# A change to a kernel

A Trainium2 kernel in raw Bass for eight cores. Each change is traced through the code before it is run; then its result is given, and at the end why.

## The inputs

From the reference program:

~~~python
D_MODEL = 1024
BATCH = 1
SEQ = 512
DEPTH = 1
MEM_LEN = 256
EPS = 1e-6
M_HEADS = 4
M_INNER = 2 * D_MODEL
M_HD = M_INNER // M_HEADS
M_CONV = 4
M_CHUNK = 128
A_HEADS = 8
A_QK = D_MODEL // 16
A_V = 2 * A_QK
A_WIDTH = A_HEADS * A_V
Q_BLOCK = 128
X_HEADS = 4
X_HD = D_MODEL // X_HEADS
X_WIDTH = X_HEADS * X_HD
REL_BUCKETS = 32
REL_MAX_DIST = 128
D_FF = 2816
N_BRANCH = 3
IN_SIZES = [M_INNER, M_INNER, M_HEADS, M_HEADS,
            A_HEADS * 2 * A_QK, A_HEADS * 2 * A_QK, A_WIDTH,
            X_WIDTH, N_BRANCH * D_MODEL]
IN_WIDTH = sum(IN_SIZES)
IN_SPLITS = [int(s) for s in np.cumsum(IN_SIZES)[:-1]]
kernel_name = 'hybrid_mlstm_diffattn_xattn_block'
~~~

The reference program's inputs, by name, type and shape, before any split over the cores:

~~~text
x: float32 [1, 512, 1024]
mem: float32 [1, 256, 1024]
positions: int32 [512]
rel_bias: float32 [32, 8]
ffn1_norm: float32 [1, 1024]
ffn1_w_gu: float32 [1, 1024, 5632]
ffn1_w_down: float32 [1, 2816, 1024]
mix_norm: float32 [1, 1024]
mem_norm: float32 [1, 1024]
w_in: float32 [1, 1024, 11272]
b_if: float32 [1, 8]
b_gate: float32 [1, 3072]
m_conv_w: float32 [1, 4, 2048]
m_conv_b: float32 [1, 2048]
m_wq: float32 [1, 4, 512, 512]
m_wk: float32 [1, 4, 512, 512]
m_wv: float32 [1, 4, 512, 512]
m_head_norm: float32 [1, 2048]
a_lam_q1: float32 [1, 64]
a_lam_k1: float32 [1, 64]
a_lam_q2: float32 [1, 64]
a_lam_k2: float32 [1, 64]
a_head_norm: float32 [1, 1024]
w_mem_kv: float32 [1, 1024, 2048]
w_branch_m: float32 [1, 2048, 1024]
w_branch_a: float32 [1, 1024, 1024]
w_branch_x: float32 [1, 1024, 1024]
w_out: float32 [1, 1024, 1024]
ffn2_norm: float32 [1, 1024]
ffn2_w_gu: float32 [1, 1024, 5632]
ffn2_w_down: float32 [1, 2816, 1024]
final_norm: float32 [1024]
~~~

## The kernel

This version passes the check below. Parts that the changes do not touch are left out, as marked.

~~~python
from contextlib import ExitStack
import numpy as np
import concourse.bass as bass
from concourse import mybir
F32 = mybir.dt.float32
F32R = mybir.dt.float32r
BF16 = mybir.dt.bfloat16
I32 = mybir.dt.int32
ALU = mybir.AluOpType
ACT = mybir.ActivationFunctionType
AX = mybir.AxisListType
CORES = 8
P = 128
S = 512
Q = S // CORES
OWN = slice(S - Q, S)
D = 1024
KD = D // P
NT = S // P
F = 2816
KF = F // P
COLS = 256
EPS = 1e-6
KB = 1024
MEM = 256
MT = MEM // P
M_HEADS = 4
M_INNER = 2 * D
M_HD = M_INNER // M_HEADS
MK = M_HD // P
XM = M_HEADS * MK
A_HEADS = 8
A_QK = 64
X_HEADS = 4
X_HD = D // X_HEADS
BUCKETS = 32
LAM_INIT = 0.2
M_SCALE = M_HD ** -0.5
A_SCALE = A_QK ** -0.5
X_SCALE = X_HD ** -0.5
HIDE = -1e30
KEYS4 = S // 4
QSTEP = 16
BSTEPS = Q // QSTEP
HALF = D // 2
C_XM, C_O, C_IF = 0, M_INNER, 2 * M_INNER
C_QA = C_IF + 2 * M_HEADS
C_KA, C_VA, C_QX, C_G = C_QA + D, C_QA + 2 * D, C_QA + 3 * D, C_QA + 4 * D
F_ROW = 32
GU = F // COLS
PARTS = ((0, 4), (4, 8), (8, GU))
LAST = len(PARTS) - 1
AHEAD = 2
HI_SLOTS = 3
def fill_blocks(h):
    if h + 1 < M_HEADS:
        return ("xm", 2 * (h + 1)), ("xm", 2 * (h + 1) + 1)
    return (("va", 0), ("va", 1)) if h + 1 == M_HEADS else (("va", 2), ("va", 3))
def next_fill(h):
    return fill_blocks(h + 1)[0] if h + 1 < M_HEADS else ("va", 2)
def fill_shape(name):
    return name, ("w_xm" if name[0] == "xm" else "w_va"), name[1], KD, COLS, True
def side_blocks(h):
    if h < 3:
        return [(("g", h, c), "w_g", 4 * h + c, 2, D, False) for c in range(4)]
    return [(("qa", c), "w_qa", c, 2, D, False) for c in range(4)]
def weight_blocks():
    order = []
    def split(name, tensor, index, kts=KD, cols=COLS):
        order.append((name, tensor, index, kts, cols, True))
    def plain(name, tensor, index, kts, cols):
        order.append((name, tensor, index, kts, cols, False))
    split(("gate1", 0), "gu1", 0)
# ... lines 74 to 98 left out
        order.extend(side_blocks(h))
        order.append(fill_shape(f1))
    plain(("wv", M_HEADS - 1), "wv", M_HEADS - 1, MK, M_HD)
    for name in fill_blocks(M_HEADS):
        order.append(fill_shape(name))
    for c in range(4):
        split(("ka", c), "w_ka", c)
        for b in range(2):
            plain(("bm", 2 * c + b), "w_bm", 2 * c + b, 2, D)
    for name in ("bx", "ba", "out"):
        for c in range(4):
            plain((name, c), f"w_{name}", c, 2, D)
    for i in range(GU + 2):
        if i < GU:
            for kh in range(2):
                plain(("gu2", i, kh), "gu2", 2 * i + kh, 4, 2 * COLS)
# ... lines 115 to 117 left out
BLOCKS = weight_blocks()
NUMBER = {b[0]: n for n, b in enumerate(BLOCKS)}
SPLIT = [n for n, b in enumerate(BLOCKS) if b[5]]
SPLIT_NO = {n: i for i, n in enumerate(SPLIT)}
HALVED = [b[0] for b in BLOCKS if b[0][0] in ("down1", "xm", "va", "ka")]
HALF_NO = {name: i for i, name in enumerate(HALVED)}
SLOTS = ([(144 + 8 * i, None) for i in range(4)] + [(136, ("up1", 3))]
         + [(120, ("xm", 2)), (128, ("xm", 2))]
         + [(16 + 8 * i, ("ka", 3)) for i in range(4)] + [(176 + 8 * i, ("ka", 3)) for i in range(3)]
         + [(48, ("bx", 3)), (56, ("bx", 3))])
def ring():
    held = [-1 if gate is None else NUMBER[gate] for _, gate in SLOTS]
    loads = [0] * len(SLOTS)
    out = []
    for n in range(len(BLOCKS)):
        slot = min((s for s in range(len(SLOTS)) if held[s] < n), key=lambda s: held[s])
        loads[slot] += 1
        out.append((slot, loads[slot], held[slot]))
        held[slot] = n
    return out
RING = ring()
TURNS = ["qx"]
# ... lines 140 to 142 left out
TURN = {n: i for i, n in enumerate(TURNS)}
ROWS = [n for n in TURNS if n[0] != "y"]
ROW = {n: i for i, n in enumerate(ROWS)}
PAR = {}
# ... lines 147 to 151 left out
PAR_COLS = _col
C_IDENT, C_FOLD, C_MASK = 0, P, 2 * P
CONST_COLS = 2 * P + Q
def build(nc, t):
    with ExitStack() as ctx:
        build_in(nc, t, ctx)
def build_in(nc, t, ctx):
    def sem(name):
        return ctx.enter_context(nc.semaphore(name))
    base = -(-nc.sbuf_base // 64) * 64
    def at(name, kb, shape, dtype=F32):
        return nc.alloc_sbuf_tensor_at(name, shape, dtype, offset=base + int(kb * KB))
    xT = at("xT", 0, [P, KD, S])
    h_hl = at("h_hl", 16, [P, 2, KD, S], F32R)
# ... lines 166 to 205 left out
    g_sig = at("g_sig", 0, [P, 3, HALF])
    ym = at("ym", 6, [P, XM, Q])
    q_x = at("q_x", 10, [P, KD, Q])
    yx = at("yx", 12, [P, KD, Q])
# ... lines 210 to 229 left out
    pv_f = at("pv_f", 103, [P, MK, Q])
    qa_bd = at("qa_bd", 104, [P, A_HEADS, P])
    o_f = at("o_f", 108, [P, COLS])
    y_t = at("y_t", 109, [P, COLS])
    junk = at("junk", 110, [P, COLS], BF16)
    va = at("va", 48, [P, NT, D])
    bias_sb = [at(f"bias_sb{i}", 64.0625 + 2 * i, [P, S]) for i in range(4)]
    probs = [at(f"probs{i}", 72.125 + 2 * i, [P, S]) for i in range(2)]
    a_T = [at(f"a_T{i}", 76.125 + i, [P, NT, Q]) for i in range(2)]
    a_mix = [at(f"a_mix{i}", 78.125 + 0.25 * i, [P, Q]) for i in range(2)]
    ka = [at(f"ka{i}", 80.125 + 2 * i, [P, S]) for i in range(4)]
    o_sq = at("o_sq", 88.125, [P, A_HEADS, Q])
    ya = at("ya", 90.125, [P, A_HEADS, Q])
    merged = at("merged", 96, [P, HALF])
    m_t = at("m_t", 98, [P, HALF])
    mg = at("mg", 100, [P, KD, Q])
    n_f = at("n_f", 102, [P, KD, Q])
    act2_T = at("act2_T", 104, [P, KF, Q])
    gs2 = [at(f"gs2_{i}", 109.5 + 0.5 * i, [P, P]) for i in range(2)]
    act2 = [at(f"act2_{i}", 110.5 + 0.5 * i, [P, P]) for i in range(2)]
    fin_gain = at("fin_gain", 92.125, [P, HALF])
    y_out = at("y_out", 88.125, [P, HALF])
    w_raw = [at(f"w_raw{i}", kb, [P, 2048]) for i, (kb, _) in enumerate(SLOTS)]
    w_lo = [at(f"w_lo{i}", kb, [P, 2048], F32R) for i, (kb, _) in enumerate(SLOTS)]
    w_hi = [at(f"w_hi{i}", 176 + 8 * i, [P, 2048], F32R) for i in range(HI_SLOTS)]
    ident = cst[:, C_IDENT:C_IDENT + P]
    fold = cst[:, C_FOLD:C_FOLD + P]
    stack = cst[:, C_FOLD:C_FOLD + Q]
    mask = cst[:, C_MASK:C_MASK + Q]
    bias_dram = nc.dram_tensor("bias_dram", [A_HEADS * 4, Q, KEYS4], F32, kind="Internal").ap()
    pair = [ctx.enter_context(nc.psum_tensor(f"pair{i}", [P, 2, S], F32)) for i in range(4)]
    def bank(b):
        return pair[b // 2][:, b % 2, :]
    def turned(b, tiles=MK):
        return bank(b)[:, 0:tiles * Q].rearrange("p (k q) -> p k q", q=Q)
    def pcol(name, k=0, n=1):
        return par[:, PAR[name][0] + k:PAR[name][0] + k + n]
    def half_rows(half):
        return slice(half * Q, (half + 1) * Q)
    def quarter(n):
        return slice(n * COLS, (n + 1) * COLS)
    raw_loaded = [sem(f"raw_loaded{i}") for i in range(len(SLOTS))]
    hi_made, lo_made, block_done, half_done = sem("hi_made"), sem("lo_made"), sem("block_done"), sem("half_done")
# ... lines 273 to 297 left out
    zeros_made, va_made, ka_made = sem("zeros_made"), sem("va_made"), sem("ka_made")
    a_scored, a_shifted, a_exp, a_mixed = sem("a_scored"), sem("a_shifted"), sem("a_exp"), sem("a_mixed")
    a_turned, a_T_made, a_out = sem("a_turned"), sem("a_T_made"), sem("a_out")
    a_sq_made, a_summed, a_r_made, ya_made = sem("a_sq_made"), sem("a_summed"), sem("a_r_made"), sem("ya_made")
    x_scored, x_max, x_exp, x_mixed = sem("x_scored"), sem("x_max"), sem("x_exp"), sem("x_mixed")
    x_turned, x_T_made, x_out, yx_made = sem("x_turned"), sem("x_T_made"), sem("x_out"), sem("yx_made")
# ... lines 304 to 311 left out
    def done(engine, name):
        engine.wait_ge(block_done, NUMBER[name] + 1)
    def tile_done(engine, name, j):
        if j == 0:
            engine.wait_ge(half_done, HALF_NO[name] + 1)
        else:
            done(engine, name)
    @block.sync
    def _(sp):
        for g in range(4):
            sp.dma_start(xT[:, 2 * g:2 * g + 2, :], t["xT"][:, 2 * g:2 * g + 2, :]).then_inc(x_loaded[g], 16)
        for n, (name, tensor, index, kts, cols, _) in enumerate(BLOCKS):
            slot, _, old = RING[n]
            if old >= 0:
                sp.wait_ge(block_done, old + 1)
            sp.dma_start(w_raw[slot][:, 0:kts * cols].rearrange("p (k c) -> p k c", c=cols), t[tensor][index])\
                .then_inc(raw_loaded[slot], 16)
        out_rows = t["out"].rearrange("q (j h c) -> h q j c", h=2, c=P)
        sp.wait_ge(out_made, 1)
# ... lines 331 to 335 left out
    def _(pool):
        pool.dma_start(pos_i[:, :], t["pos"]).then_inc(pos_loaded, 16)
        pool.dma_start(rb[:, :], t["rb"]).then_inc(pos_loaded, 16)
        pool.memset(ones[:, :], 1.0).then_inc(consts_made, 1)
        pool.memset(eps_c[:, :], EPS).then_inc(consts_made, 1)
        pool.memset(lamc[0:A_QK, :], 1.0).then_inc(consts_made, 1)
        pool.wait_ge(h_ready, KD)
        pool.dma_start(mem_f[:, :, :], t["memT"]).then_inc(mem_loaded, 16)
        for i in range(BSTEPS):
            pool.wait_ge(bias_made, i + 1)
            for j in range(4):
                pool.dma_start(bias_dram[:, i * QSTEP + 4 * j:i * QSTEP + 4 * j + 4, :],
                               bias_out[j * 32:(j + 1) * 32, :].rearrange("p (q c) -> p q c", q=4))\
                    .then_inc(bias_stored, 16)
        pool.wait_ge(bias_stored, 64 * BSTEPS)
        pool.wait_ge(xo_made, 1)
        pool.wait_ge(h_ready, 2 * KD)
        pool.wait_ge(h_own_made, 1)
        for half in range(2):
            pool.dma_start(g_sig[half_rows(half), :, :].rearrange("q b c -> q (b c)"),
                           t["b_gate"][half:half + 1, :].to_broadcast([Q, 3 * HALF])).then_inc(bg_loaded, 16)
        pool.memset(qa_bd[:, :, :], 0.0).then_inc(zeros_made, 1)
        pool.wait_ge(pv_ready, M_HEADS)
        for e in range(A_HEADS):
            if e >= 4:
                pool.wait_ge(a_shifted, e - 3)
            for half in range(2):
                pool.dma_start(bias_sb[e % 4][half_rows(half), :].rearrange("q (k c) -> q k c", k=4),
                               bias_dram[4 * e:4 * e + 4, :, :].rearrange("k q c -> q k c"))\
                    .then_inc(bias_loaded[e % 4], 16)
        pool.wait_ge(x_turned, 1)
        for half in range(2):
            pool.dma_start(fin_gain[half_rows(half), :], t["fin_gain"][half:half + 1, :].to_broadcast([Q, HALF]))\
                .then_inc(fin_loaded, 16)
        pool.wait_ge(fin_loaded, 32)
        pool.wait_ge(bg_loaded, 32)
    @block.scalar
    def _(act):
        a = nc.scalar
        chain = [0]
        def link(ins):
            chain[0] += 1
            ins.then_inc(chain_a, 1)
            act.wait_ge(chain_a, chain[0])
        def hi(n):
            kts, cols = BLOCKS[n][3:5]
            slot, loads, _ = RING[n]
            i = SPLIT_NO[n]
            act.wait_ge(raw_loaded[slot], 16 * loads)
            if i >= HI_SLOTS:
                act.wait_ge(block_done, SPLIT[i - HI_SLOTS] + 1)
            a.activation(w_hi[i % HI_SLOTS][:, 0:kts * cols], w_raw[slot][:, 0:kts * cols], ACT.Copy)\
                .then_inc(hi_made, 1)
        def ahead(name):
            hi(SPLIT[SPLIT_NO[NUMBER[name]] + AHEAD])
        def hi_of(name):
            hi(NUMBER[name])
        def ln_table():
            link(a.activation(smalls[:, 49:50], eps_c[:, 0:1], ACT.Ln))
        def rsqrt_mean(ready, count, out, ln, src, n, made):
            ln_table()
            act.wait_ge(ready, count)
            link(a.activation(ln, src, ACT.Ln, bias=eps_c[:, 0:1], scale=1.0 / n))
            a.activation(out, ln, ACT.Exp, scale=-0.5).then_inc(made, 1)
# ... lines 400 to 403 left out
        for g in range(4):
            act.wait_ge(x_loaded[g], 16)
            a.activation(sq[:, 2 * g:2 * g + 2, :], xT[:, 2 * g:2 * g + 2, :], ACT.Square).then_inc(sq_made, 1)
        hi(0)
        rsqrt_mean(sum_ready, 1, rinv[:, :], lnv[:, :], bank(4), D, r_made)
        for k in range(KD):
            act.wait_ge(h_f_made, k + 1)
            a.activation(h_hl[:, 0, k, :], act_f[:, k % 2, :], ACT.Copy).then_inc(h_hi_made, 1)
        hi(1)
        def bias_step(i):
            act.wait_ge(bias_summed, i + 1)
            if i:
                act.wait_ge(bias_stored, 64 * i)
            a.activation(bias_out[:, :], bank(7), ACT.Identity, bias=rb_base).then_inc(bias_made, 1)
        def mem_kv(c):
            done(act, ("mem", c))
            src = bank(c % 2).rearrange("p (j n) -> p j n", j=2)
            if c < 4:
                dst = k_x[:, 2 * c:2 * c + 2, :]
            else:
                dst = v_x[:, :, (c - 4) * COLS:(c - 3) * COLS]
            a.activation(dst, src, ACT.Copy).then_inc(mem_kv_made, 1)
        def gate_act(i):
            done(act, ("gate1", i))
            if i:
                act.wait_ge(act_made, i)
            a.activation(gate_s[:, :, :], pair[0][:, :, :], ACT.Silu).then_inc(gate_made, 1)
        ahead(("gate1", 0))
        gate_act(0)
        for p, (lo, hi_) in enumerate(PARTS):
            for i in range(lo, hi_):
# ... lines 435 to 442 left out
                if i == 1:
                    act.wait_ge(mem_loaded, 16)
                    a.activation(mem_sq[:, :, :], mem_f[:, :, :], ACT.Square).then_inc(mem_sq_made, 1)
                if i == 2:
                    rsqrt_mean(mem_summed, 1, rinv[:, 0:MEM], lnv[:, 0:MEM], bank(5)[:, 0:MEM], D, mem_r_made)
# ... lines 448 to 479 left out
        def rows(name, src):
            i = ROW[name]
            if i >= 2:
                act.wait_ge(tok_turned, TURN[ROWS[i - 2]] + 1)
            a.activation(tok[i % 2][:, 0:src.shape[1]], src, ACT.Copy).then_inc(tok_made, 1)
        def tap3(x):
            h, e = divmod(x, MK)
            act.wait_ge(xm_made, x + 1)
            a.activation(xc[h % 2][:, e, :], xm_f[h % 2][:, e, 3:3 + S], ACT.Identity, bias=pcol("m_conv_b", x),
                         scale=pcol("m_conv_w", 16 * 3 + x)).then_inc(tap_made, 1)
        def silu(x):
            h, e = divmod(x, MK)
            act.wait_ge(conv_made, x + 1)
            a.activation(xc[h % 2][:, e, :], xc[h % 2][:, e, :], ACT.Silu).then_inc(silu_made, 1)
        def va_copy(c, j):
            tile_done(act, ("va", c), j)
            a.activation(va[:, 2 * j:2 * j + 2, c * COLS:(c + 1) * COLS],
                         bank(j).rearrange("p (s n) -> p s n", s=2), ACT.Copy).then_inc(va_made, 1)
        def token_major(h, st):
            act.wait_ge(xt_turned, NT * h + st + 1)
            a.activation(xm_tok[:, st, :], bank(2), ACT.Copy).then_inc(xt_made, 1)
# ... lines 501 to 533 left out
        def head_sq(h):
            done(act, ("wv", h))
            act.wait_ge(den_made, h + 1)
            a.activation(junk[:, :], bank(3)[:, 0:COLS], ACT.Square, scale=smalls[:, 36:37],
                         accum_out=smalls[:, 40:41]).then_inc(y_sq_made, 1)
        def head_rms(h):
            act.wait_ge(y_folded, h + 1)
            link(a.activation(smalls[:, 41:42], bank(7)[:, 386:387], ACT.Ln, bias=eps_c[:, 0:1], scale=1.0 / M_HD))
            a.activation(smalls[:, 42:43], smalls[:, 41:42], ACT.Exp, scale=-0.5).then_inc(rms_made, 1)
        for h in range(M_HEADS):
# ... lines 544 to 546 left out
            def after_tile(f, j):
                if more:
                    tap3(x0 + 2 * f + j)
                else:
                    va_copy(f, j)
# ... lines 552 to 573 left out
            if h < 3:
                act.wait_ge(g_added, h + 1)
                a.activation(g_sig[:, h, :], g_sig[:, h, :], ACT.Sigmoid).then_inc(g_sig_made, 1)
            else:
                done(act, ("qa", 3))
# ... lines 579 to 585 left out
            if more:
                silu(x0 + 3)
        def ka_copy(e):
            tile_done(act, ("ka", e // 2), e % 2)
            if e >= 4:
                act.wait_ge(a_scored, e - 3)
            a.activation(ka[e % 4][:, :], bank(e % 2), ACT.Copy).then_inc(ka_made, 1)
        def exps(e):
            act.wait_ge(a_shifted, e + 1)
            a.activation(probs[e % 2][:, :], probs[e % 2][:, :], ACT.Exp, bias=smalls[:, 8 + e % 2:9 + e % 2],
                         scale=A_SCALE, accum_out=smalls[:, 10 + e % 2:11 + e % 2]).then_inc(a_exp, 1)
        def a_copy(e):
            act.wait_ge(a_turned, e + 1)
            a.activation(a_T[e % 2][:, :, :], turned(6 + e % 2), ACT.Copy).then_inc(a_T_made, 1)
        def a_square(n):
            act.wait_ge(a_out, 4 * n + 4)
            a.activation(o_sq[:, 4 * n:4 * n + 4, :].rearrange("p h q -> p (h q)"), bank(2 - n)[:, 0:COLS], ACT.Square)\
                .then_inc(a_sq_made, 1)
        def a_rms(n):
            flat = o_sq[:, 4 * n:4 * n + 4, :].rearrange("p h q -> p (h q)")
            act.wait_ge(a_summed, n + 1)
            link(a.activation(flat, bank(4 + 2 * n)[:, 0:COLS], ACT.Ln, bias=eps_c[:, 0:1], scale=1.0 / P))
            a.activation(flat, flat, ACT.Exp, scale=-0.5).then_inc(a_r_made, 1)
# ... lines 609 to 613 left out
        hi_of(("ka", 0))
        va_copy(3, 0)
        va_copy(3, 1)
        hi_of(("ka", 1))
        ka_copy(0)
        ka_copy(1)
        exps(0)
        exps(1)
        hi_of(("ka", 2))
        ka_copy(2)
        ka_copy(3)
        a_copy(0)
        a_copy(1)
        hi_of(("ka", 3))
        exps(2)
        exps(3)
        ka_copy(4)
        a_copy(2)
        a_copy(3)
        ka_copy(5)
# ... lines 634 to 647 left out
        def mg_copy(n):
            act.wait_ge(mg_turned, n + 1)
            a.activation(mg[:, 4 * n:4 * n + 4, :], turned(6 + n), ACT.Copy).then_inc(mg_made, 1)
        def rms(first, out, made):
            for n in range(2):
                act.wait_ge(x2_made, first + n + 1)
                a.activation(m_t[:, quarter(n)], xo[:, quarter(n)], ACT.Square,
                             accum_out=smalls[:, 43 + n:44 + n]).then_inc(x2_sq_made, 1)
            ln_table()
            act.wait_ge(x2_folded, first // 2 + 1)
            link(a.activation(smalls[:, 45:46], bank(7)[:, 386:387], ACT.Ln, bias=eps_c[:, 0:1], scale=1.0 / D))
            a.activation(out, smalls[:, 45:46], ACT.Exp, scale=-0.5).then_inc(made, 1)
# ... lines 660 to 663 left out
        def act2_copy(i):
            act.wait_ge(act2_turned, i + 1)
            a.activation(act2_T[:, 2 * i:2 * i + 2, :], turned(2 + i % 2, 2), ACT.Copy).then_inc(act2_ready, 1)
        for i in range(GU + 1):
            if i < GU:
# ... lines 669 to 677 left out
    def _(dve):
        v = nc.vector
        chain = [0]
        def link(ins):
            chain[0] += 1
            ins.then_inc(chain_d, 1)
            dve.wait_ge(chain_d, chain[0])
        def lo(n):
            kts, cols = BLOCKS[n][3:5]
            slot, i = RING[n][0], SPLIT_NO[n]
            dve.wait_ge(hi_made, i + 1)
            w = slice(0, kts * cols)
            v.tensor_tensor(w_lo[slot][:, w], w_raw[slot][:, w], w_hi[i % HI_SLOTS][:, w].bitcast(F32), ALU.subtract)\
                .then_inc(lo_made, 1)
        def ahead(name):
            lo(SPLIT[SPLIT_NO[NUMBER[name]] + AHEAD])
        def lo_of(name):
            lo(NUMBER[name])
        def cols_bc(cols, tiles):
            return cols.unsqueeze(2).to_broadcast([P, tiles, Q])
        def positions():
# ... lines 699 to 732 left out
        def bias_step(i):
            if i >= 2:
                dve.wait_ge(bias_summed, i - 1)
            v.tensor_tensor(past[i % 2][:, :, :],
                            pq_s[:, i * QSTEP:(i + 1) * QSTEP].unsqueeze(2).to_broadcast([P, QSTEP, KEYS4]),
                            pk_s[:, :].unsqueeze(1).to_broadcast([P, QSTEP, KEYS4]), ALU.is_ge).then_inc(past_made, 1)
        def norm_all(gain, ready, k0, k1, base):
            def h_f(k):
                if k - k0 >= 2:
                    dve.wait_ge(ready, base + k - 1)
                elif k == k0 and base + k0:
                    dve.wait_ge(*((ready, base + k0) if k0 else (act_ready, GU)))
                v.scalar_tensor_tensor(out=act_f[:, k % 2, :], in0=xT[:, k, :], scalar=pcol(gain, k), in1=rinv[:, :],
                                       op0=ALU.mult, op1=ALU.mult).then_inc(h_f_made, 1)
# ... lines 747 to 809 left out
        def xm_copy(x):
            h, e = divmod(x, MK)
            tile_done(dve, ("xm", x // 2), x % 2)
            v.tensor_tensor(xm_f[h % 2][:, e, 3:3 + S], bank(x % 2), valid[:, :], ALU.mult).then_inc(xm_made, 1)
        def taps(x):
            h, e = divmod(x, MK)
            dve.wait_ge(tap_made, x + 1)
            for tap in range(3):
                ins = v.scalar_tensor_tensor(out=xc[h % 2][:, e, :], in0=xm_f[h % 2][:, e, tap:tap + S],
                                             scalar=pcol("m_conv_w", 16 * tap + x), in1=xc[h % 2][:, e, :],
                                             op0=ALU.mult, op1=ALU.add)
                if tap < 2:
                    link(ins)
            ins.then_inc(conv_made, 1)
        def turned_copy(name, dst, b=7, tiles=MK):
            dve.wait_ge(tok_turned, TURN[name] + 1)
            v.tensor_copy(dst, turned(b, tiles)).then_inc(fm_made, 1)
# ... lines 827 to 830 left out
        link(v.scalar_tensor_tensor(out=g_a[:, :], in0=g_f[:, :], scalar=0.0, in1=g_a[:, :], op0=ALU.min,
                                    op1=ALU.subtract))
# ... lines 833 to 880 left out
        def pv_copy(h):
            dve.wait_ge(pv_ready, h + 1)
            v.tensor_copy(pv_f[:, :, :], bank(6)[:, COLS:].rearrange("p (s q) -> p s q", q=Q)).then_inc(pv_made, 1)
            den, d = bank(7)[:, 384:385], smalls[:, 38:39]
            link(v.scalar_tensor_tensor(out=d, in0=den, scalar=-1.0, in1=em_c[:, h:h + 1], op0=ALU.mult, op1=ALU.max))
            link(v.tensor_tensor(d, den, d, ALU.max))
            v.reciprocal(smalls[:, 36:37], d).then_inc(den_made, 1)
        def y_tok(h):
            dve.wait_ge(o_made, h + 1)
            dve.wait_ge(rms_made, h + 1)
            rr = smalls[:, 37:38]
            link(v.tensor_tensor(rr, smalls[:, 36:37], smalls[:, 42:43], ALU.mult))
            v.scalar_tensor_tensor(out=y_t[:, :], in0=bank(3)[:, 0:COLS], scalar=rr, in1=o_f[:, :], op0=ALU.mult,
                                   op1=ALU.mult).then_inc(y_tok_made, 1)
        def y_m(h):
            dve.wait_ge(tok_turned, TURN[f"y{h}"] + 1)
            v.tensor_tensor(ym[:, MK * h:MK * (h + 1), :], turned(7), cols_bc(pcol("m_head_norm", MK * h, MK), MK),
                            ALU.mult).then_inc(fm_made, 1)
        for h in range(M_HEADS):
# ... lines 900 to 917 left out
            if h < 3:
                if h == 0:
                    dve.wait_ge(bg_loaded, 32)
                done(dve, ("g", h, 3))
                v.tensor_tensor(g_sig[:, h, :], bank(4), g_sig[:, h, :], ALU.add).then_inc(g_added, 1)
            lo_of(next_fill(h))
            if more:
# ... lines 925 to 934 left out
        def shift(e):
            dve.wait_ge(a_scored, e + 1)
            dve.wait_ge(bias_loaded[e % 4], 32 * (e // 4 + 1))
            if e >= 2:
                dve.wait_ge(a_turned, e - 1)
            top = smalls[:, 12 + e % 2:13 + e % 2]
            link(v.tensor_tensor_reduce(probs[e % 2][:, :], bank(4 + e % 2), bias_sb[e % 4][:, :], 1.0, HIDE * 10,
                                        ALU.add, ALU.max, top))
            v.tensor_scalar(smalls[:, 8 + e % 2:9 + e % 2], top, -A_SCALE, None, ALU.mult).then_inc(a_shifted, 1)
        def mix(e):
            dve.wait_ge(a_exp, e + 1)
            r = smalls[:, 14 + e % 2:15 + e % 2]
            link(v.reciprocal(r, smalls[:, 10 + e % 2:11 + e % 2]))
            link(v.tensor_tensor(r, r, lamc[:, :], ALU.mult))
            v.tensor_scalar(a_mix[e % 2][:, :], stack, r, None, ALU.mult).then_inc(a_mixed, 1)
        def a_norm(n):
            r = slice(4 * n, 4 * n + 4)
            dve.wait_ge(a_r_made, n + 1)
            link(v.tensor_tensor(ya[:, r, :], turned(2 - n), o_sq[:, r, :], ALU.mult))
            v.tensor_tensor(ya[:, r, :], ya[:, r, :], cols_bc(par[:, PAR_COLS + 4 * n:PAR_COLS + 4 * n + 4], 4),
                            ALU.mult).then_inc(ya_made, 1)
        pv_copy(M_HEADS - 1)
        lo_of(("va", 3))
        y_tok(M_HEADS - 1)
        lo_of(("ka", 0))
# ... lines 960 to 984 left out
            mix(e)
        dve.wait_ge(g_sig_made, 3)
        done(dve, ("bm", 7))
        v.tensor_tensor(merged[:, :], bank(3), g_sig[:, 0, :], ALU.mult).then_inc(bm_used, 1)
        a_norm(0)
        done(dve, ("bx", 3))
        link(v.tensor_tensor(m_t[:, :], bank(0), g_sig[:, 2, :], ALU.mult))
        dve.wait_ge(bm_used, 1)
        v.tensor_tensor(merged[:, :], merged[:, :], m_t[:, :], ALU.add).then_inc(bx_used, 1)
        a_norm(1)
        done(dve, ("ba", 3))
        dve.wait_ge(bx_used, 1)
        for n in range(2):
            c = quarter(n)
            link(v.tensor_tensor(m_t[:, c], bank(5)[:, c], g_sig[:, 1, c], ALU.mult))
            v.tensor_tensor(merged[:, c], merged[:, c], m_t[:, c], ALU.add).then_inc(merged_made, 1)
        done(dve, ("out", 3))
        for n in range(2):
# ... lines 1003 to 1027 left out
    def _(pe):
        mm = nc.tensor.matmul
        def take(name):
            n = NUMBER[name]
            kts, cols = BLOCKS[n][3:5]
            slot, i = RING[n][0], SPLIT_NO[n]
            pe.wait_ge(lo_made, i + 1)
            return (w_hi[i % HI_SLOTS][:, 0:kts * cols].rearrange("p (k c) -> p k c", c=cols),
                    w_lo[slot][:, 0:kts * cols].rearrange("p (k c) -> p k c", c=cols))
        def product(out, wh, wl, xh, xl, first, last):
            mm(out, wh, xh, start=first, stop=False)
            mm(out, wh, xl, start=False, stop=False)
            return mm(out, wl, xh, start=False, stop=last)
        def own(name, out, x, k0=0, first=True, last=True):
            n = NUMBER[name]
            kts, cols = BLOCKS[n][3:5]
            slot, loads, _ = RING[n]
            pe.wait_ge(raw_loaded[slot], 16 * loads)
            w = w_raw[slot][:, 0:kts * cols].rearrange("p (k h c) -> p k h c", k=kts, h=2)
            for k in range(kts):
                for half in range(2):
                    ins = mm(out[half_rows(half), :], x(k0 + k), w[:, k, half, :], start=first and k == 0,
                             stop=last and k == kts - 1, tile_position=(0, half * Q))
            ins.then_inc(block_done, 1)
        def h_tile(k):
            return h_own[:, k, :]
        def turn(name):
            n = TURN[name]
            if name[0] == "y":
                pe.wait_ge(y_tok_made, int(name[1]) + 1)
                src = y_t
            else:
                pe.wait_ge(tok_made, ROW[name] + 1)
                src = tok[ROW[name] % 2]
            if n:
                pe.wait_ge(fm_made, n)
            for j in range(4 if name in ("qx", "qa") else 2):
                ins = nc.tensor.transpose(bank(7)[:, j * P:(j + 1) * P], src[:, j * P:(j + 1) * P], ident)
            ins.then_inc(tok_turned, 1)
        def all_tokens(name, outs, x_hl, ready=None):
            wh, wl = take(name)
            kts = BLOCKS[NUMBER[name]][3]
            for k in range(kts):
                if ready:
                    pe.wait_ge(ready[0], ready[1] + k + 1)
                for j, out in enumerate(outs):
                    c = slice(j * P, (j + 1) * P)
                    ins = product(out, wh[:, k, c], wl[:, k, c], x_hl[:, 0, k, :], x_hl[:, 1, k, :], k == 0,
                                  k == kts - 1)
            ins.then_inc(block_done, 1)
        def tile_of(name, j, out, x_hl):
            wh, wl = take(name)
            kts = BLOCKS[NUMBER[name]][3]
            c = slice(j * P, (j + 1) * P)
            for k in range(kts):
                ins = product(out, wh[:, k, c], wl[:, k, c], x_hl[:, 0, k, :], x_hl[:, 1, k, :], k == 0, k == kts - 1)
            ins.then_inc(block_done if j else half_done, 1)
        def mem_block(c):
            if c < 2:
# ... lines 1087 to 1111 left out
        def bias_step(i):
            pe.wait_ge(past_made, i + 1)
            if i:
                pe.wait_ge(bias_made, i)
            for j in range(4):
                for part in range(3):
                    ins = mm(bank(7)[j * 32:(j + 1) * 32, :], step_b[part][:, :],
                             past[i % 2][:, 4 * j:4 * j + 4, :].rearrange("p q c -> p (q c)"), start=part == 0,
                             stop=part == 2, tile_position=(0, 32 * j))
            ins.then_inc(bias_summed, 1)
        def gate_block(i):
            if i:
                pe.wait_ge(gate_made, i)
            all_tokens(("gate1", i), [pair[0][:, j, :] for j in range(2)], h_hl, (h_ready, 0) if i == 0 else None)
        def mix_sum(m):
            if m == 0:
                pe.wait_ge(act_made, GU)
            pe.wait_ge(mix_sq_made, m + 1)
            mm(bank(2), ones[:, :], sqb[m % 2][:, :], start=m == 0, stop=m == KD - 1).then_inc(mix_summed, 1)
# ... lines 1131 to 1170 left out
        def xm_tile(x):
            if x < 2:
                pe.wait_ge(mem_kv_made, 8)
            else:
                pe.wait_ge(xm_made, x - 1)
            tile_of(("xm", x // 2), x % 2, bank(x % 2), h_hl)
        def va_tile(c, j):
            if c:
                pe.wait_ge(va_made, 2 * (c - 1) + j + 1)
            else:
                pe.wait_ge(xm_made, XM - 1 + j)
            wh, wl = take(("va", c))
            for st in (2 * j, 2 * j + 1):
                out = bank(j)[:, st % 2 * COLS:(st % 2 + 1) * COLS]
                r = slice(st * P, (st + 1) * P)
                for k in range(KD):
                    ins = product(out, h_hl[:, 0, k, r], h_hl[:, 1, k, r], wh[:, k, :], wl[:, k, :], k == 0, k == KD - 1)
            ins.then_inc(block_done if j else half_done, 1)
# ... lines 1189 to 1237 left out
        def token_major(h, st):
            n = NT * h + st
            if n:
                pe.wait_ge(xt_made, n)
            for e in range(MK):
                ins = nc.tensor.transpose(bank(2)[:, e * P:(e + 1) * P],
                                          xm_f[h % 2][:, e, 3 + st * P:3 + (st + 1) * P], ident)
            ins.then_inc(xt_turned, 1)
        def head_num(h):
            if h == 0:
                pe.wait_ge(yx_made, 1)
            pe.wait_ge(pv_made, h + 1)
            own(("wv", h), bank(3)[:, 0:COLS], lambda k: pv_f[:, k, :])
        def head_fold(h):
            pe.wait_ge(y_sq_made, h + 1)
            mm(bank(7)[:, 386:387], fold, smalls[:, 40:41], start=True, stop=True).then_inc(y_folded, 1)
        for h in range(M_HEADS):
            def fill_tile(f, j):
                if h + 1 < M_HEADS:
                    xm_tile(MK * (h + 1) + 2 * f + j)
                else:
                    va_tile(f, j)
# ... lines 1260 to 1295 left out
            pe.wait_ge(sw_made, h + 1)
            pe.wait_ge(xt_made, NT * (h + 1))
            for e in range(MK):
                for st in range(NT):
# ... lines 1300 to 1302 left out
                for st in range(NT):
                    ins = mm(bank(7)[half_rows(half), 384:385], s_w[:, st, :], ones[:, 0:1], start=st == 0,
                             stop=st == NT - 1, tile_position=(0, half * Q))
            ins.then_inc(pv_ready, 1)
        def ka_tile(e):
            c, j = divmod(e, 2)
            if c:
                pe.wait_ge(ka_made, e - 1)
            else:
                pe.wait_ge(va_made, 7 + j)
            tile_of(("ka", c), j, bank(j), h_hl)
        def scores(e):
            pe.wait_ge(ka_made, e + 1)
            if e >= 2:
                pe.wait_ge(a_shifted, e - 1)
            mm(bank(4 + e % 2), qa_bd[:, e, :], ka[e % 4][:, :], start=True, stop=True).then_inc(a_scored, 1)
        def mixed(e):
            pe.wait_ge(a_mixed, e + 1)
            if e >= 2:
                pe.wait_ge(a_T_made, e - 1)
            for k in range(NT):
                ins = mm(bank(6 + e % 2)[:, k * Q:(k + 1) * Q], probs[e % 2][:, k * P:(k + 1) * P], a_mix[e % 2][:, :],
                         start=True, stop=True)
            ins.then_inc(a_turned, 1)
        def head_out(e):
            pe.wait_ge(a_T_made, e + 1)
            for k in range(NT):
                ins = mm(bank(2 - e // 4)[:, e % 4 * Q:(e % 4 + 1) * Q], va[:, k, e * P:(e + 1) * P], a_T[e % 2][:, k, :], start=k == 0,
                         stop=k == NT - 1)
            ins.then_inc(a_out, 1)
        def head_sum(n):
            pe.wait_ge(a_sq_made, n + 1)
            mm(bank(4 + 2 * n)[:, 0:COLS], ones[:, :], o_sq[:, 4 * n:4 * n + 4, :].rearrange("p h q -> p (h q)"),
               start=True, stop=True).then_inc(a_summed, 1)
        def bm_block(m):
            own(("bm", m), bank(3), lambda k: ym[:, k, :], 2 * m, m == 0, m == 7)
        def bx_block(c):
            own(("bx", c), bank(0), lambda k: yx[:, k, :], 2 * c, c == 0, c == 3)
        va_tile(2, 0)
        head_num(M_HEADS - 1)
        va_tile(2, 1)
        head_fold(M_HEADS - 1)
        va_tile(3, 0)
        turn(f"y{M_HEADS - 1}")
        va_tile(3, 1)
        turn("qa")
        ka_tile(0)
        ka_tile(1)
        bm_block(0)
        bm_block(1)
        pe.wait_ge(fm_made, TURN["qa"] + 1)
        scores(0)
        scores(1)
        ka_tile(2)
        ka_tile(3)
        mixed(0)
        mixed(1)
        scores(2)
        scores(3)
        bm_block(2)
        bm_block(3)
        head_out(0)
        head_out(1)
        ka_tile(4)
        mixed(2)
        mixed(3)
        ka_tile(5)
        scores(4)
        scores(5)
        bm_block(4)
        bm_block(5)
        head_out(2)
        head_out(3)
        ka_tile(6)
        mixed(4)
        mixed(5)
        ka_tile(7)
        scores(6)
        scores(7)
        bm_block(6)
        bm_block(7)
        pe.wait_ge(ka_made, 8)
        head_out(4)
        head_out(5)
        bx_block(0)
        bx_block(1)
        mixed(6)
        mixed(7)
        pe.wait_ge(a_shifted, A_HEADS)
        head_sum(0)
        bx_block(2)
        head_out(6)
        head_out(7)
        bx_block(3)
        head_sum(1)
        for c in range(4):
            if c % 2 == 0:
                pe.wait_ge(ya_made, c // 2 + 1)
            own(("ba", c), bank(5), lambda k: ya[:, k, :], 2 * c, c == 0, c == 3)
        def turn_rows(b, src, n):
            for j in range(2):
                c = n * COLS + j * P
                ins = nc.tensor.transpose(bank(b)[:, j * P:(j + 1) * P], src[:, c:c + P], ident)
            return ins
        for n in range(2):
            pe.wait_ge(merged_made, n + 1)
            turn_rows(6 + n, merged, n).then_inc(mg_turned, 1)
        for c in range(4):
            if c % 2 == 0:
# ... lines 1412 to 1416 left out
        def fold_x(first):
            pe.wait_ge(x2_sq_made, first + 2)
            for n in range(2):
                ins = mm(bank(7)[:, 386:387], fold, smalls[:, 43 + n:44 + n], start=n == 0, stop=n == 1)
            ins.then_inc(x2_folded, 1)
        def turn_act(i):
            pe.wait_ge(act2_made, i + 1)
            if i >= 2:
                pe.wait_ge(act2_ready, i - 1)
            nc.tensor.transpose(bank(2 + i % 2)[:, 0:P], act2[i % 2][:, :], ident).then_inc(act2_turned, 1)
# ... lines 1427 to 1441 left out
        fold_x(2)
def column_blocks(w, cols):
    rows, n = w.shape
    return np.ascontiguousarray(w.reshape(rows // P, P, n // cols, cols).transpose(2, 1, 0, 3))
def halved(w):
    rows, n = w.shape
    return w.reshape(rows, n // (2 * P), 2, P).transpose(0, 2, 1, 3).reshape(rows, n)
def own_blocks(w, kts):
    rows, n = w.shape
    return np.ascontiguousarray(w.reshape(-1, kts, P, n).transpose(0, 2, 1, 3))
def head_blocks(w):
    return np.concatenate([own_blocks(halved(x), MK) for x in w])
def feature_major(a):
    return np.ascontiguousarray(a.T.reshape(-1, P, a.shape[0]).transpose(1, 0, 2))
def bucket_starts():
    n = np.arange(1, 256)
    large = 16 + (np.log(np.maximum(n, 1) / np.float32(16)) / np.log(128 / 16) * 16).astype(np.int32)
    bucket = np.where(n < 16, n, np.minimum(large, BUCKETS - 1))
    first = [0.5] + [float(n[np.argmax(bucket >= b)]) for b in range(1, BUCKETS)]
    return np.tile(np.array(first, np.float32), 4).reshape(P, 1)
def constants():
    slot, q = np.arange(P)[:, None], np.arange(Q)[None, :]
    eye, own = np.eye(P, dtype=np.float32), np.eye(Q, dtype=np.float32)
    hidden = np.where(slot <= P - Q + q, 0.0, HIDE).astype(np.float32)
    return np.concatenate([eye, np.tile(own, (2, 2)), hidden], axis=1)
def layer_arrays(a):
# ... lines 1468 to 1499 left out
    before = np.concatenate([rb[0:1], rb[:-1]])
    first = np.tile(np.repeat(rb[0], 4), 4).reshape(P, 1)
    out["rb"] = np.concatenate([np.tile(rb, (4, 1)), np.tile(before, (4, 1)), first, bucket_starts()], axis=1)
    return {n: np.ascontiguousarray(x) for n, x in out.items()}
def core_arrays(a, core):
    def rotated(x):
        return np.roll(x, -Q * (core + 1), axis=0)
    valid = (np.arange(S) >= S - Q * (core + 1)).astype(np.float32)
    return {"xT": feature_major(rotated(a["x"])), "pos": rotated(a["positions"]).reshape(1, S),
            "valid": np.ascontiguousarray(np.tile(valid, (P, 1)))}
def kernel(**inputs):
# ... lines 1511 to 1520 left out
    t = {name: nc.dram_tensor(f"in_{name}", x.shape, _mybir.dt.from_np(x.dtype), kind="ExternalInput").ap()
         for name, x in maps[0].items()}
    t["out"] = nc.dram_tensor("out", (Q, D), F32, kind="ExternalOutput").ap()
# ... lines 1524 to 1528 left out
~~~

## The check

Each version is built for the chip and then run in the instruction-level simulator with its race detector on. The run must end, and the outputs must be finite and agree with the reference within bounds. A version can fail by a data race, a semaphore race, a deadlock, NaN or inf, wrong values, a read of memory that it has not written, or a refusal by the build. The simulator fills memory that was never written with NaN and refuses most reads of bytes that still belong to an earlier tile. The race detector takes semaphore waits and drains, with what follows from them, as order. Queue order serves between TensorE's matmuls and transposes, except in the row-tile case below; on another engine it does not order a compute instruction's write after an earlier compute instruction's read, whatever the distance. It also counts as data races, when nothing orders them, two engines on one PSUM bank and 32-partition quadrant, reads included; two matmuls from different row tiles of one tiling mode into one bank and quadrant; and two Pool instructions in which different Q7 cores both read or both write the same 16 partitions, the cores being counted from each operand's start partition. A wait on an engine's compute instruction covers its earlier compute instructions. Most reads of SBUF or PSUM bytes last written under another tensor's name are refused, padding included.

## Change 1, to the kernel above

~~~diff
--- before.py
+++ after.py
@@ -51,7 +51,7 @@
 PARTS = ((0, 4), (4, 8), (8, GU))
 LAST = len(PARTS) - 1
 AHEAD = 2
-HI_SLOTS = 3
+HI_SLOTS, HI_LATER = 3, 2
 def fill_blocks(h):
     if h + 1 < M_HEADS:
         return ("xm", 2 * (h + 1)), ("xm", 2 * (h + 1) + 1)
@@ -102,10 +102,13 @@
     for name in fill_blocks(M_HEADS):
         order.append(fill_shape(name))
     for c in range(4):
+        plain(("bm", 2 * c), "w_bm", 2 * c, 2, D)
         split(("ka", c), "w_ka", c)
-        for b in range(2):
-            plain(("bm", 2 * c + b), "w_bm", 2 * c + b, 2, D)
-    for name in ("bx", "ba", "out"):
+        plain(("bm", 2 * c + 1), "w_bm", 2 * c + 1, 2, D)
+        if c:
+            plain(("bx", c - 1), "w_bx", c - 1, 2, D)
+    plain(("bx", 3), "w_bx", 3, 2, D)
+    for name in ("ba", "out"):
         for c in range(4):
             plain((name, c), f"w_{name}", c, 2, D)
     for i in range(GU + 2):
@@ -121,10 +124,20 @@
 SPLIT_NO = {n: i for i, n in enumerate(SPLIT)}
 HALVED = [b[0] for b in BLOCKS if b[0][0] in ("down1", "xm", "va", "ka")]
 HALF_NO = {name: i for i, name in enumerate(HALVED)}
-SLOTS = ([(144 + 8 * i, None) for i in range(4)] + [(136, ("up1", 3))]
-         + [(120, ("xm", 2)), (128, ("xm", 2))]
-         + [(16 + 8 * i, ("ka", 3)) for i in range(4)] + [(176 + 8 * i, ("ka", 3)) for i in range(3)]
-         + [(48, ("bx", 3)), (56, ("bx", 3))])
+def hi_slots():
+    held = [-1] * HI_SLOTS
+    out = []
+    for i, n in enumerate(SPLIT):
+        later = i - SPLIT_NO[NUMBER[("if", 0)]] - 1
+        slot = i % HI_SLOTS if later < 0 else later % HI_LATER
+        out.append((slot, held[slot]))
+        held[slot] = n
+    return out
+HI = hi_slots()
+SLOTS = ([(144 + 8 * i, None) for i in range(4)] + [(136, ("up1", 3)), (192, ("if", 0))]
+         + [(120, ("xm", 2)), (128, ("xm", 2)), (88, ("ka", 0)), (96, ("ka", 0))]
+         + [(16 + 8 * i, ("ka", 3)) for i in range(4)] + [(176 + 8 * i, ("ka", 3)) for i in range(2)]
+         + [(80, ("bx", 2)), (64, ("ba", 0)), (48, ("ba", 0)), (56, ("ba", 0)), (72, ("ba", 0))])
 def ring():
     held = [-1 if gate is None else NUMBER[gate] for _, gate in SLOTS]
     loads = [0] * len(SLOTS)
@@ -233,22 +246,22 @@
     y_t = at("y_t", 109, [P, COLS])
     junk = at("junk", 110, [P, COLS], BF16)
     va = at("va", 48, [P, NT, D])
-    bias_sb = [at(f"bias_sb{i}", 64.0625 + 2 * i, [P, S]) for i in range(4)]
-    probs = [at(f"probs{i}", 72.125 + 2 * i, [P, S]) for i in range(2)]
-    a_T = [at(f"a_T{i}", 76.125 + i, [P, NT, Q]) for i in range(2)]
-    a_mix = [at(f"a_mix{i}", 78.125 + 0.25 * i, [P, Q]) for i in range(2)]
-    ka = [at(f"ka{i}", 80.125 + 2 * i, [P, S]) for i in range(4)]
-    o_sq = at("o_sq", 88.125, [P, A_HEADS, Q])
-    ya = at("ya", 90.125, [P, A_HEADS, Q])
-    merged = at("merged", 96, [P, HALF])
-    m_t = at("m_t", 98, [P, HALF])
-    mg = at("mg", 100, [P, KD, Q])
-    n_f = at("n_f", 102, [P, KD, Q])
+    bias_sb = [at(f"bias_sb{i}", 64 + 2 * i, [P, S]) for i in range(4)]
+    probs = [at(f"probs{i}", 72 + 2 * i, [P, S]) for i in range(2)]
+    a_T = [at(f"a_T{i}", 76 + i, [P, NT, Q]) for i in range(2)]
+    a_mix = [at(f"a_mix{i}", 78 + 0.25 * i, [P, Q]) for i in range(2)]
+    ka = [at(f"ka{i}", 80 + 2 * i, [P, S]) for i in range(4)]
+    o_sq = at("o_sq", 108, [P, A_HEADS, Q])
+    ya = at("ya", 110, [P, A_HEADS, Q])
+    merged = at("merged", 6, [P, HALF])
+    m_t = at("m_t", 8, [P, HALF])
+    mg = at("mg", 10, [P, KD, Q])
+    n_f = at("n_f", 12, [P, KD, Q])
     act2_T = at("act2_T", 104, [P, KF, Q])
     gs2 = [at(f"gs2_{i}", 109.5 + 0.5 * i, [P, P]) for i in range(2)]
     act2 = [at(f"act2_{i}", 110.5 + 0.5 * i, [P, P]) for i in range(2)]
-    fin_gain = at("fin_gain", 92.125, [P, HALF])
-    y_out = at("y_out", 88.125, [P, HALF])
+    fin_gain = at("fin_gain", 14, [P, HALF])
+    y_out = at("y_out", 0, [P, HALF])
     w_raw = [at(f"w_raw{i}", kb, [P, 2048]) for i, (kb, _) in enumerate(SLOTS)]
     w_lo = [at(f"w_lo{i}", kb, [P, 2048], F32R) for i, (kb, _) in enumerate(SLOTS)]
     w_hi = [at(f"w_hi{i}", 176 + 8 * i, [P, 2048], F32R) for i in range(HI_SLOTS)]
@@ -363,7 +376,7 @@
                 pool.dma_start(bias_sb[e % 4][half_rows(half), :].rearrange("q (k c) -> q k c", k=4),
                                bias_dram[4 * e:4 * e + 4, :, :].rearrange("k q c -> q k c"))\
                     .then_inc(bias_loaded[e % 4], 16)
-        pool.wait_ge(x_turned, 1)
+        pool.wait_ge(x_out, 1)
         for half in range(2):
             pool.dma_start(fin_gain[half_rows(half), :], t["fin_gain"][half:half + 1, :].to_broadcast([Q, HALF]))\
                 .then_inc(fin_loaded, 16)
@@ -382,9 +395,10 @@
             slot, loads, _ = RING[n]
             i = SPLIT_NO[n]
             act.wait_ge(raw_loaded[slot], 16 * loads)
-            if i >= HI_SLOTS:
-                act.wait_ge(block_done, SPLIT[i - HI_SLOTS] + 1)
-            a.activation(w_hi[i % HI_SLOTS][:, 0:kts * cols], w_raw[slot][:, 0:kts * cols], ACT.Copy)\
+            hi_slot, before = HI[i]
+            if before >= 0:
+                act.wait_ge(block_done, before + 1)
+            a.activation(w_hi[hi_slot][:, 0:kts * cols], w_raw[slot][:, 0:kts * cols], ACT.Copy)\
                 .then_inc(hi_made, 1)
         def ahead(name):
             hi(SPLIT[SPLIT_NO[NUMBER[name]] + AHEAD])
@@ -589,7 +603,7 @@
             tile_done(act, ("ka", e // 2), e % 2)
             if e >= 4:
                 act.wait_ge(a_scored, e - 3)
-            a.activation(ka[e % 4][:, :], bank(e % 2), ACT.Copy).then_inc(ka_made, 1)
+            a.activation(ka[e % 4][:, :], bank(0), ACT.Copy).then_inc(ka_made, 1)
         def exps(e):
             act.wait_ge(a_shifted, e + 1)
             a.activation(probs[e % 2][:, :], probs[e % 2][:, :], ACT.Exp, bias=smalls[:, 8 + e % 2:9 + e % 2],
@@ -599,7 +613,7 @@
             a.activation(a_T[e % 2][:, :, :], turned(6 + e % 2), ACT.Copy).then_inc(a_T_made, 1)
         def a_square(n):
             act.wait_ge(a_out, 4 * n + 4)
-            a.activation(o_sq[:, 4 * n:4 * n + 4, :].rearrange("p h q -> p (h q)"), bank(2 - n)[:, 0:COLS], ACT.Square)\
+            a.activation(o_sq[:, 4 * n:4 * n + 4, :].rearrange("p h q -> p (h q)"), bank(2 - 2 * n)[:, 0:COLS], ACT.Square)\
                 .then_inc(a_sq_made, 1)
         def a_rms(n):
             flat = o_sq[:, 4 * n:4 * n + 4, :].rearrange("p h q -> p (h q)")
@@ -617,13 +631,13 @@
         hi_of(("ka", 1))
         ka_copy(0)
         ka_copy(1)
+        hi_of(("ka", 2))
         exps(0)
         exps(1)
-        hi_of(("ka", 2))
         ka_copy(2)
-        ka_copy(3)
         a_copy(0)
         a_copy(1)
+        ka_copy(3)
         hi_of(("ka", 3))
         exps(2)
         exps(3)
@@ -687,7 +701,7 @@
             slot, i = RING[n][0], SPLIT_NO[n]
             dve.wait_ge(hi_made, i + 1)
             w = slice(0, kts * cols)
-            v.tensor_tensor(w_lo[slot][:, w], w_raw[slot][:, w], w_hi[i % HI_SLOTS][:, w].bitcast(F32), ALU.subtract)\
+            v.tensor_tensor(w_lo[slot][:, w], w_raw[slot][:, w], w_hi[HI[i][0]][:, w].bitcast(F32), ALU.subtract)\
                 .then_inc(lo_made, 1)
         def ahead(name):
             lo(SPLIT[SPLIT_NO[NUMBER[name]] + AHEAD])
@@ -950,7 +964,7 @@
         def a_norm(n):
             r = slice(4 * n, 4 * n + 4)
             dve.wait_ge(a_r_made, n + 1)
-            link(v.tensor_tensor(ya[:, r, :], turned(2 - n), o_sq[:, r, :], ALU.mult))
+            link(v.tensor_tensor(ya[:, r, :], turned(2 - 2 * n), o_sq[:, r, :], ALU.mult))
             v.tensor_tensor(ya[:, r, :], ya[:, r, :], cols_bc(par[:, PAR_COLS + 4 * n:PAR_COLS + 4 * n + 4], 4),
                             ALU.mult).then_inc(ya_made, 1)
         pv_copy(M_HEADS - 1)
@@ -988,7 +1002,7 @@
         v.tensor_tensor(merged[:, :], bank(3), g_sig[:, 0, :], ALU.mult).then_inc(bm_used, 1)
         a_norm(0)
         done(dve, ("bx", 3))
-        link(v.tensor_tensor(m_t[:, :], bank(0), g_sig[:, 2, :], ALU.mult))
+        link(v.tensor_tensor(m_t[:, :], bank(1), g_sig[:, 2, :], ALU.mult))
         dve.wait_ge(bm_used, 1)
         v.tensor_tensor(merged[:, :], merged[:, :], m_t[:, :], ALU.add).then_inc(bx_used, 1)
         a_norm(1)
@@ -1032,7 +1046,7 @@
             kts, cols = BLOCKS[n][3:5]
             slot, i = RING[n][0], SPLIT_NO[n]
             pe.wait_ge(lo_made, i + 1)
-            return (w_hi[i % HI_SLOTS][:, 0:kts * cols].rearrange("p (k c) -> p k c", c=cols),
+            return (w_hi[HI[i][0]][:, 0:kts * cols].rearrange("p (k c) -> p k c", c=cols),
                     w_lo[slot][:, 0:kts * cols].rearrange("p (k c) -> p k c", c=cols))
         def product(out, wh, wl, xh, xl, first, last):
             mm(out, wh, xh, start=first, stop=False)
@@ -1306,11 +1320,11 @@
             ins.then_inc(pv_ready, 1)
         def ka_tile(e):
             c, j = divmod(e, 2)
-            if c:
-                pe.wait_ge(ka_made, e - 1)
+            if e:
+                pe.wait_ge(ka_made, e)
             else:
-                pe.wait_ge(va_made, 7 + j)
-            tile_of(("ka", c), j, bank(j), h_hl)
+                pe.wait_ge(va_made, 7)
+            tile_of(("ka", c), j, bank(0), h_hl)
         def scores(e):
             pe.wait_ge(ka_made, e + 1)
             if e >= 2:
@@ -1327,7 +1341,7 @@
         def head_out(e):
             pe.wait_ge(a_T_made, e + 1)
             for k in range(NT):
-                ins = mm(bank(2 - e // 4)[:, e % 4 * Q:(e % 4 + 1) * Q], va[:, k, e * P:(e + 1) * P], a_T[e % 2][:, k, :], start=k == 0,
+                ins = mm(bank(2 - e // 4 * 2)[:, e % 4 * Q:(e % 4 + 1) * Q], va[:, k, e * P:(e + 1) * P], a_T[e % 2][:, k, :], start=k == 0,
                          stop=k == NT - 1)
             ins.then_inc(a_out, 1)
         def head_sum(n):
@@ -1337,7 +1351,7 @@
         def bm_block(m):
             own(("bm", m), bank(3), lambda k: ym[:, k, :], 2 * m, m == 0, m == 7)
         def bx_block(c):
-            own(("bx", c), bank(0), lambda k: yx[:, k, :], 2 * c, c == 0, c == 3)
+            own(("bx", c), bank(1), lambda k: yx[:, k, :], 2 * c, c == 0, c == 3)
         va_tile(2, 0)
         head_num(M_HEADS - 1)
         va_tile(2, 1)
@@ -1347,53 +1361,54 @@
         va_tile(3, 1)
         turn("qa")
         ka_tile(0)
+        bm_block(0)
         ka_tile(1)
-        bm_block(0)
         bm_block(1)
         pe.wait_ge(fm_made, TURN["qa"] + 1)
         scores(0)
         scores(1)
         ka_tile(2)
-        ka_tile(3)
         mixed(0)
         mixed(1)
+        bm_block(2)
+        ka_tile(3)
+        bm_block(3)
         scores(2)
         scores(3)
-        bm_block(2)
-        bm_block(3)
+        pe.wait_ge(va_made, 8)
+        bx_block(0)
         head_out(0)
         head_out(1)
         ka_tile(4)
         mixed(2)
         mixed(3)
+        bm_block(4)
         ka_tile(5)
+        bm_block(5)
         scores(4)
         scores(5)
-        bm_block(4)
-        bm_block(5)
+        bx_block(1)
         head_out(2)
         head_out(3)
         ka_tile(6)
         mixed(4)
         mixed(5)
+        bm_block(6)
         ka_tile(7)
+        bm_block(7)
         scores(6)
         scores(7)
-        bm_block(6)
-        bm_block(7)
+        bx_block(2)
         pe.wait_ge(ka_made, 8)
         head_out(4)
         head_out(5)
-        bx_block(0)
-        bx_block(1)
+        bx_block(3)
         mixed(6)
         mixed(7)
         pe.wait_ge(a_shifted, A_HEADS)
         head_sum(0)
-        bx_block(2)
         head_out(6)
         head_out(7)
-        bx_block(3)
         head_sum(1)
         for c in range(4):
             if c % 2 == 0:
~~~

### Trace

1. The hunks, in order.
- `HI_LATER = 2` joins `HI_SLOTS`.
- `weight_blocks` interleaves bm, ka and bx; ba and out follow.
- `hi_slots()` maps each split block to a w_hi slot. Blocks after ("if",0) use slots 0 and 1.
- `SLOTS` grows from 16 to 21. New: 192 gated if0; 88 and 96 gated ka0; 80 gated bx2; 64 and 72 gated ba0. The gate of 48 and 56 becomes ba0, and 192 leaves the ka3 group.
- Placement: bias_sb, probs, a_T, a_mix and ka move down slightly. o_sq goes to 108, ya 110, merged 6, m_t 8, mg 10, n_f 12, fin_gain 14, y_out 0.
- Pool waits on `x_out` instead of `x_turned`.
- `hi`, `lo` and `take` use `HI`.
- Both ka tiles use bank 0, bx uses bank 1, and heads 4-7 of `head_out` use bank 0. `a_square`, `a_norm` and the m_t product follow.
- ACT moves `hi_of(("ka",2))` and `ka_copy(3)`. PE is reordered.

2. Does the load order equal the PE completion order, which `block_done` counts? The new list is bm0 ka0 bm1 | bm2 ka1 bm3 bx0 | bm4 ka2 bm5 bx1 | bm6 ka3 bm7 bx2 | bx3 | ba. PE runs ka_tile(0) (half_done), bm0, ka_tile(1) (ka0 done), bm1; ka_tile(2), bm2, ka_tile(3), bm3, bx0; ka_tile(4), bm4, ka_tile(5), bm5, bx1; ka_tile(6), bm6, ka_tile(7), bm7, bx2, bx3; then ba. The two orders are identical.

3. Ring by hand, with ka0 = K. Then bm1 K+1, bm2 K+2, ka1 K+3, bm3 K+4, bx0 K+5, bm4 K+6, ka2 K+7, bm5 K+8, bx1 K+9, bm6 K+10, ka3 K+11, bm7 K+12, bx2 K+13, bx3 K+14, ba0 K+15. Eight slots circulate up to K (144-168, 136, 192, 120, 128). So ka2 waits for K-1 = bm0. K+8 to K+10 take the three slots held at K, and ka3 waits for K+1 = bm1. Every old number is below the block that waits for it.

4. Can ACT stall at a hi?
- hi(ka0) needs va2 done. The lines just before it (609-613) are left out. va_tile(2,1) needs va_made 4, head_num(3) and lo(va2), none of which follows hi(ka0) as far as printed.
- hi(ka1) needs va3, which `va_copy(3, 1)` has already awaited.
- hi(ka2) needs ka0 (awaited by ka_copy(1)) and the raw load behind bm0, which PE finishes before ka_tile(1). It stands before exps(0) and depends on no exp.
- hi(ka3) needs ka1 done, which ka_copy(3) awaited. Its raw load needs bm1.

None blocks on a later ACT instruction.

5. Cycle through the new PE order? ka_tile(2) waits ka_made 2. mixed(0) and mixed(1) need exps 0 and 1, then bm2. ka_tile(3) waits ka_made 3 = ka_copy(2), which stands before a_copy(0) on ACT. ka_copy(3) follows a_copy(1), whose a_turned 2 comes from mixed(1). Middle trip: ka_tile(4) waits ka_made 4; ACT does exps 2 and 3 (scores 2 and 3 are before bx0), then ka_copy(4); mixed(2), mixed(3), bm4; ka_tile(5) waits ka_made 5; a_copy(2) and a_copy(3) precede ka_copy(5). No cycle there. The DVE lines 960-984 and ACT lines 634-647 are left out, so the last trip is not fully visible.

6. The w_hi transition. For later = 0, slot 0 waits on whatever last held slot 0, which can be if0 itself if SPLIT_NO of if0 is a multiple of 3. Could an `ahead` call then wait on a block that ACT still has to serve? The order of the first splits (weight_blocks lines 74-98) and the ACT calls around them are left out; this stays open. In the head loop, next_fill(h) waits for the first fill block of head h, and the second fill waits for that of the previous head; PE reaches both earlier. Slot 192 gated by if0: w_hi[2] holds only blocks up to if0, so its readers are finished.

7. Bank 0. ka_tile(0) waits va_made 7, which is va_copy(3,0), the last reader of bank 0. Later tiles wait `ka_made, e`, the copy of tile e-1. head_out(4) follows `pe.wait_ge(ka_made, 8)`. a_square(1) waits a_out 8, and PE goes on to bank 5 and bank 6. Bank 1: bx_block(0) follows `pe.wait_ge(va_made, 8)`, which covers va_copy(3,1). The bx sum stays open across ka tiles, but nothing else with start writes bank 1, so its bits survive. DVE reads bank 1 after `done(dve, ("bx", 3))`.

8. Bank 3: bm0 now runs before ka_tile(1). Its earlier readers head_sq(3) and y_tok(3) ended before y_tok_made 4, which turn("y3") waited for. ym tiles 0 and 1, those of head 0, were made in the head loop; those of head 3 (bm6, bm7) are covered by the fm_made wait.

9. SBUF gates. 16-48 is h_hl: last reader ka3. 48-64 is va: head_out(7) precedes ba0. 64-72 is bias_sb: `pe.wait_ge(a_shifted, A_HEADS)` precedes ba0. 72-80 is probs, a_T and a_mix, read by mixed(7) and head_out(7). 80-88 is ka: scores(7) precedes bx2. 176-192 is w_hi 0 and 1: ka3 is the last split. The Trainium skill's "TensorE: Matmul & The Clock Gate" states that matmuls start and end in program order, so one block_done covers earlier reads.

10. Slots 88 and 96 gated ka0. pv_f at 103-104 is read by head_num(3), before ka0. Is any 88-104 tensor of the new placement still used later? o_sq, ya, fin_gain, y_out, merged, m_t, mg and n_f all left that range, and qa_bd begins at 104. The other head-phase tensors are declared in lines left out; the old code filled 92.125 by DMA after pv_ready 4, consistent with a dead region.

11. Reused low bytes. ym is 16·64·4 = 4096 bytes, 6-10. merged (6-8) is written after bm7 done; m_t (8-10) after bx3 done. mg (10-12) lies on q_x, long consumed, written after mg_turned. n_f (12-14) lies on yx, whose readers are bx blocks. y_out (0-2) lies on g_sig plane 0, read for merged; DVE then waits `bm_used`. fin_gain (14-16): Pool has pv_ready 4, and head_num(0) waited yx_made 1 first, so the cross-attention stage is over whatever x_out counts.

12. o_sq (108-110) covers o_f and y_t. a_square(0) waits a_out 4, after turn("y3"), which itself follows y_tok(3)'s read of o_f. ya (110-112) covers junk, written by ACT before a_r_made. Bytes 111.5-112 have no printed owner. act2_T (104-109.5), gs2 and act2 lie on o_sq and ya, read by a_norm and ba blocks; gu2 work comes after those.

13. The 0.0625 and 0.125 shifts: bias_sb0 at 64 now meets va's end exactly (16 KiB from 48). Its DMA waits pv_ready 4. probs at 72 is first written after a_scored 1, and ka at 80 after half_done of ka tile 0. Earlier head tensors are consumed on PE by then.

14. Weighing. No printed line gives a race or a cycle. The riskiest new access is the raw load into 88-104 during attention, closed by the block_done wait on ka0; next is the two-slot w_hi rotation around if0, whose early calls are unseen and which would show as a deadlock. The forecast is a pass.

Verdict before the run: it passes the check (chance of passing: 77 in 100).

### Result

The version passed the check. It also gave the right result on a Trainium2 chip.

## Why change 1 passed

A near version failed with a data race:

~~~text
RaceCondition: Single-core race (core 0)
WRITE(w_raw17_170) without proper synchronization with prior op READ(bias_sb2_128) which is DVE instruction #385, but this WRITE is only synchronized with DVE instructions through #384. The current op is SDMA packets on HWDGE queue of SP (qSPDynamicHW) engines 0,1,2,3,4,5,6,7,8,9,10,11,12,13,14,15 (#132 on engine 0).
[cut]
~~~

From that version to this one:

~~~diff
--- before.py
+++ after.py
@@ -138,5 +138,5 @@
          + [(120, ("xm", 2)), (128, ("xm", 2)), (88, ("ka", 0)), (96, ("ka", 0))]
          + [(16 + 8 * i, ("ka", 3)) for i in range(4)] + [(176 + 8 * i, ("ka", 3)) for i in range(2)]
-         + [(80, ("bx", 2)), (64, ("bx", 3)), (48, ("ba", 0)), (56, ("ba", 0)), (72, ("ba", 0))])
+         + [(80, ("bx", 2)), (64, ("ba", 0)), (48, ("ba", 0)), (56, ("ba", 0)), (72, ("ba", 0))])
 def ring():
     held = [-1 if gate is None else NUMBER[gate] for _, gate in SLOTS]
~~~

The tightest place is the weight slot at 64 KiB. `w_raw17` spans 64-72, which is `bias_sb0` to `bias_sb3`; the last reads are `shift(4)` to `shift(7)` on DVE. SP writes there after waiting only for `block_done` of the gate block, so that count must imply all eight shifts.

With gate `("ba", 0)` it does. PE runs `pe.wait_ge(a_shifted, A_HEADS)` before `head_sum(0)`, `head_out(6)`, `head_out(7)`, `head_sum(1)` and the first ba block. Each shift's `a_shifted` increment follows its linked bias read.

The near version gated 64 with `("bx", 3)`. In the new PE order `bx_block(3)` stands before that wait. The newest shift PE then knows of comes from `scores(7)`, whose `pe.wait_ge(a_shifted, e - 1)` asks for 6, so only shifts 0 to 5 are ordered by `a_shifted`. PE has also awaited `mix(5)` through `mixed(5)`; its place on DVE is in lines left out, but the message shows that it does not cover the read. `shift(6)` reads `bias_sb[e % 4]` = `bias_sb2`, the buffer in the message. DVE #385 is likely that read, and #384 the last instruction covered.

The rule comes from the message and the code: a DMA over a buffer that another engine reads needs a semaphore path from its last reader, and a load gate gives, besides PE's own earlier reads, only what PE had awaited by that block. The same slot written as `w_raw17` could otherwise replace bias bytes before the shift reads them; that effect was not run on the chip.

The trace in hindsight. The forecast was right. Step 9 decided it with `pe.wait_ge(a_shifted, A_HEADS)` before ba0, the line the near version's gate bypassed. Recounted: 21 slots against 16, the ring from K to K+15, `ka_made` 2, 3, 4 and 5, `va_made` 7 and 8, and the byte ranges all hold. Step 14 ranked 88-104 as riskiest, while the near run shows 64-72 was the delicate one, closed in step 9. The pass settles for the simulator the open doubts of step 5 (last trip), step 6 (`w_hi` rotation at if0) and step 10 (owners of 88-104). Those three, and step 4 at lines 609-613, rested on left-out lines.

To carry over. When weight slots are gated by a block's completion and the consumer order is changed, check for each slot that the gate block is issued after the wait that proves the last read, by another engine, of the bytes underneath.
